# A change to a kernel

A Trainium2 kernel in Tile. Each change is traced through the code before it is run; then its result is given, and at the end why.

## The inputs

From the reference program:

~~~python
D_MODEL = 1024
BATCH = 1
SEQ = 512
DEPTH = 1
DEC_BATCH = 8
DEC_SEQ = 8
PAST_LEN = 4096
PAGE_SIZE = 128
MIX_WIDTH = 2 * D_MODEL
SSD_WIDTH = MIX_WIDTH // 2
RWKV_WIDTH = MIX_WIDTH - SSD_WIDTH
SSD_HEAD_DIM = 64
SSD_HEADS = SSD_WIDTH // SSD_HEAD_DIM
SSD_GROUPS = 2
SSD_HPG = SSD_HEADS // SSD_GROUPS
SSD_STATE = 128
SSD_CONV = 4
SSD_CHUNK = 128
SSD_CONV_DIM = SSD_WIDTH + 2 * SSD_GROUPS * SSD_STATE
RWKV_HEAD_DIM = 64
RWKV_HEADS = RWKV_WIDTH // RWKV_HEAD_DIM
DECAY_LORA = 64
AAA_LORA = 64
GATE_LORA = 128
RWKV_PROJ = 3 * RWKV_WIDTH + DECAY_LORA + AAA_LORA + GATE_LORA
IN_PROJ = SSD_WIDTH + SSD_CONV_DIM + SSD_HEADS + RWKV_PROJ
IN_SPLITS = (SSD_WIDTH, SSD_WIDTH + SSD_CONV_DIM, SSD_WIDTH + SSD_CONV_DIM + SSD_HEADS)
XBC_SPLITS = (SSD_WIDTH, SSD_WIDTH + SSD_GROUPS * SSD_STATE)
RWKV_SPLITS = (RWKV_WIDTH, 2 * RWKV_WIDTH, 3 * RWKV_WIDTH, 3 * RWKV_WIDTH + DECAY_LORA,
               3 * RWKV_WIDTH + DECAY_LORA + AAA_LORA)
PLE_DIM = 256
~~~

The reference program's inputs, by name, type and shape:

~~~text
x_prompt: float32 [1, 512, 1024]
x_sample: float32 [8, 8, 1024]
state_ssm: float32 [1, 8, 16, 64, 128]
state_conv: float32 [1, 8, 3, 1536]
state_wkv: float32 [1, 8, 16, 64, 64]
state_shift: float32 [1, 8, 1, 3328]
p_prompt: float32 [1, 1, 512, 256]
p_sample: float32 [1, 8, 8, 256]
norm_mix: float32 [1, 1024]
w_in: float32 [1, 1024, 5904]
conv_w: float32 [1, 4, 1536]
conv_b: float32 [1, 1536]
dt_bias: float32 [1, 16]
a_log: float32 [1, 16]
d_skip: float32 [1, 16]
ssd_norm: float32 [1, 1024]
shift_mu: float32 [1, 3328]
w0: float32 [1, 1024]
w2: float32 [1, 64, 1024]
a0: float32 [1, 1024]
a2: float32 [1, 64, 1024]
g2: float32 [1, 128, 1024]
k_k: float32 [1, 1024]
k_a: float32 [1, 1024]
r_k: float32 [1, 1024]
ln_x_w: float32 [1, 1024]
ln_x_b: float32 [1, 1024]
w_out: float32 [1, 2048, 1024]
norm_ffn: float32 [1, 1024]
w_gate: float32 [1, 1024, 2816]
w_up: float32 [1, 1024, 2816]
w_down: float32 [1, 2816, 1024]
norm_ple: float32 [1, 1024]
w_ple_gate: float32 [1, 1024, 1024]
w_ple_proj: float32 [1, 256, 1024]
norm_final: float32 [1024]
~~~

## The kernel

This version passes the check below. Parts that the changes do not touch are left out, as marked.

~~~python
import math
from contextlib import ExitStack
import concourse.bass as bass
import concourse.tile as tile
from concourse import mybir
from concourse.masks import make_identity
F32 = mybir.dt.float32
F32R = mybir.dt.float32r
AF = mybir.ActivationFunctionType
ALU = mybir.AluOpType
AX = mybir.AxisListType
PSUM = bass.MemoryType.PSUM
DRAM = bass.MemoryType.DRAM
P = 128
D = 1024
NT = 576
ND = 64
HALF = 288
KT = D // P
NFF = 22
C_DECAY = math.exp(-0.5)
EPS = 1e-6
GN_EPS = 64e-5
PV = {}
_at = 0
for _name, _n in (
    ("norm_mix", 8), ("shift_mu", 26), ("w0", 8), ("a0", 8), ("k_k", 8), ("k_a", 8), ("r_k", 8),
    ("ln_x_w", 8), ("ln_x_b", 8), ("conv_w", 48), ("conv_b", 12), ("d_skip", 8), ("ssd_norm", 8),
    ("norm_ffn", 8), ("norm_ple", 8), ("norm_final", 8),
):
    PV[_name] = (_at, _n)
    _at += _n
PV_COLS = _at
NSLOT = 10
SLOT = 603
RW_LORA, RW_GATE = 24, 25
G0AT = 5
NPART = 5
PLE = 0
SQP = (1, 4)
ZF = (2, 2, 1, 1)
FILL = (5, 5, 4, 4)
FP = ((1, 0, 1, 0, 1, 0, 0, 0), (1, 0, 1, 0, 1, 0, 0, 0), (1, 0, 1, 0, 1, 0, 0, 0), (1, 0, 0, 0, 1, 0, 0, 3))
def in_tiles(q):
    return [8 + 2 * q, 9 + 2 * q, 2 * q, 2 * q + 1, 16 + 2 * q, 17 + 2 * q]
CONV_BC = [8, 9, 10, 11]
CONV_X = [0, 1, 2, 3, 4, 5, 6, 7]
def projections():
    rest = [("xbc", c) for c in CONV_BC] + [("dt", 0)] + [("xbc", c) for c in CONV_X] + [("z", c) for c in range(8)]
    out = []
    for q in range(4):
        out += [(q, c) for c in in_tiles(q)]
        out += rest[:FILL[q]]
        rest = rest[FILL[q]:]
    return out + rest
def hybrid_step(ctx, tc, A):
    nc = tc.nc
    V, S, G, T = nc.vector, nc.scalar, nc.gpsimd, nc.tensor
    dbg = A.get("dbg")
    mark = A.get("mark", lambda s: None)
    cp = ctx.enter_context(tc.tile_pool(name="cp", bufs=1))
    wp = ctx.enter_context(tc.tile_pool(name="wp", bufs=2))
    xp = ctx.enter_context(tc.tile_pool(name="xp", bufs=8))
    lin = ctx.enter_context(tc.tile_pool(name="lin", bufs=2, space=PSUM))
    dp = ctx.enter_context(tc.tile_pool(name="dp", bufs=1, space=DRAM))
    uid = [0]
    def nm(s):
        uid[0] += 1
        return f"{s}_{uid[0]}"
    def act(out, in_, func=AF.Copy, scale=1.0, bias=0.0):
        S.activation(out, in_, func, bias=bias, scale=scale)
    lins, turn = [lin], [0]
    def lin_bank():
        turn[0] += 1
        return lins[turn[0] // 2 % len(lins)].tile([P, 1024], F32, tag="lin", name=nm("lin"))
    def lin_ps(off=224):
        return lin_bank()[:, off:off + NT]
    def bank(pool, tag, bufs):
        return pool.tile([P, 512], F32, tag=tag, name=nm(tag), bufs=bufs)
    HV = ((0, HALF), (HALF, NT))
    WIN = ((0, 0, 128), (1, 128, 128), (2, 256, 128), (3, 384, 128), (4, 448, 128))
    def const(name, shape, dt=F32):
        return cp.tile(shape, dt, tag=name, name=name)
    pv = const("pv", [P, PV_COLS])
    nc.sync.dma_start(pv[:], A["pv"])
    sm16 = const("sm16", [16, 2])
    nc.sync.dma_start(sm16[:], A["sm16"])
    nega = const("nega", [16, 1])
    S.activation(nega[:], sm16[:, 1:2], AF.Exp)
    V.tensor_scalar(nega[:], nega[:], -1.0, None, ALU.mult)
    def par(name, i=0):
        at, _ = PV[name]
        return pv[:, at + i:at + i + 1]
    ident = const("ident", [P, P])
    make_identity(nc, ident)
    ones = const("ones", [P, P])
    G.memset(ones[:], 1.0)
    blk = const("blk", [P, P])
    G.memset(blk[:], 0.0)
    G.memset(blk[0:64, 0:64], 1.0)
    G.memset(blk[64:128, 64:128], 1.0)
    eps_t = const("eps_t", [P, 3])
    G.memset(eps_t[:, 2:3], 0.5)
    G.memset(eps_t[:, 0:1], EPS)
    G.memset(eps_t[:, 1:2], GN_EPS)
    cen = const("cen", [P, P])
    V.scalar_tensor_tensor(cen[:], blk[:], -1.0 / 64, ident[:], ALU.mult, ALU.add)
    def keep(out, pattern, base, cm, op=ALU.is_ge):
        G.affine_select(out=out, in_=out, pattern=pattern, compare_op=op, fill=0.0, base=base,
                        channel_multiplier=cm)
    gmask = const("gmask", [P, 2, 64], mybir.dt.bfloat16)
    dgmask = const("dgmask", [P, 2, 64], mybir.dt.bfloat16)
    for m in (gmask, dgmask):
        G.memset(m[:], 1.0)
        for h in range(2):
            keep(m[h * 64:h * 64 + 64, 0, :], [[1, 64]], -1, -1)
            keep(m[h * 64:h * 64 + 64, 1, :], [[1, 64]], 0, -1)
# ... lines 118 to 122 left out
    for i in range(2):
        V.tensor_tensor(dgmask[:, i, :].rearrange("p (b t) -> p b t", b=8),
                        dgmask[:, i, :].rearrange("p (b t) -> p b t", b=8),
                        dmb[:].unsqueeze(2).to_broadcast([P, 8, 8]), ALU.mult)
    hw = const("hw", [P, 76])
    at, _ = PV["w0"]
# ... lines 129 to 140 left out
    def split(src, pool, tags, shape, lo_eng=None, hi=None, lo=None, **kw):
        hi = hi if hi is not None else pool.tile(shape, F32R, tag=tags[0], name=nm(tags[0]), **kw)
        lo = lo if lo is not None else pool.tile(shape, F32R, tag=tags[1], name=nm(tags[1]), **kw)
        act(hi[:], src)
        flip[0] += 1
        eng = lo_eng or (G if flip[0] % 2 else V)
        eng.tensor_tensor(lo[:], src, hi[:].bitcast(F32), ALU.subtract)
        return hi, lo
    def wsplit(src, n, hi=None, lo=None):
        raw = wp.tile([P, 512], F32, tag="raw", name=nm("raw"), bufs=3)
        nc.sync.dma_start(raw[:, 0:n], src)
        if hi is None:
            hi = wp.tile([P, 512], F32R, tag="whi", name=nm("whi"))
            lo = wp.tile([P, 512], F32R, tag="wlo", name=nm("wlo"))
        act(hi[:, 0:n], raw[:, 0:n])
        flip[0] += 1
        eng = G if flip[0] % 2 else V
        eng.tensor_tensor(lo[:, 0:n], raw[:, 0:n], hi[:, 0:n].bitcast(F32), ALU.subtract)
        return hi, lo
    ahead = []
    def wload(nk, hi=None, lo=None):
        if ahead:
            return ahead.pop(0)
        n = nk * P
        src = A["wts"][wat[0]:wat[0] + P * n].rearrange("(p n) -> p n", p=P)
        wat[0] += P * n
        return wsplit(src, n, hi, lo)
    def mm3(ps, whi, wlo, xhi, xlo, first, last, halves=None):
        for a, b in halves or HV:
            T.matmul(ps[:, a:b], whi, xhi[:, a:b], start=first, stop=False)
            T.matmul(ps[:, a:b], whi, xlo[:, a:b], start=False, stop=False)
            T.matmul(ps[:, a:b], wlo, xhi[:, a:b], start=False, stop=last)
    def linear(xs, ps):
        nk = len(xs)
        for k in range(0, nk, 4):
            b = min(4, nk - k)
            hi, lo = wload(b)
            for i in range(b):
                xh, xl = xs[k + i]
                mm3(ps, hi[:, i * P:(i + 1) * P], lo[:, i * P:(i + 1) * P], xh, xl, k + i == 0, k + i == nk - 1)
    def fsum(ps, w, x):
        for a, b in HV:
            T.matmul(ps[:, a:b], w, x[:, a:b], start=True, stop=True)
    mix = ExitStack()
    sp = mix.enter_context(tc.tile_pool(name="sp", bufs=1, side="right"))
    s2_ = ExitStack()
    s2 = s2_.enter_context(tc.tile_pool(name="s2", bufs=1, side="right"))
    early_ = ExitStack()
    se = early_.enter_context(tc.tile_pool(name="se", bufs=1))
    sq_ = mix.enter_context(tc.tile_pool(name="sq", bufs=1, space=PSUM))
    rmask = se.tile([P, NT], mybir.dt.bfloat16, tag="rmask", name="rmask")
# ... lines 192 to 194 left out
    sst = se.tile([P, 26, 9], F32, tag="sst", name="sst")
    nc.sync.dma_start(sst[:], A["s_shift"])
    sho = se.tile([P, 26, 9], F32, tag="sho", name="sho")
    def cx_ps():
        return bank(sq_, "cx", 2)
    def tr_ps():
        return bank(sq_, "tr", 1)
    def cb_ps():
        return bank(sq_, "cb", 1)
    def slot(name, shape=None, dt=F32):
        return se.tile(shape or [P, NT], dt, tag="s", name=nm(name), bufs=NSLOT)
    def cslot(name, shape=None, dt=F32):
        return sp.tile(shape or [P, NT], dt, tag="cv", name=nm(name), bufs=3)
    def dram(name, n, shape=(P, NT)):
        return [dp.tile(list(shape), F32, tag=f"{name}{j}", name=f"{name}_d{j}") for j in range(n)]
    part_d = dram("part", NPART)
    gate_d, yr_d, pp_d, bv_d = dram("gate", 8), dram("yr", 8), dram("pp", 8), dram("bv", 8)
    xbc_d, sz_d = dram("xbc", 12), dram("sz", 8)
    dt_d = dp.tile([16, NT], F32, tag="dt", name="dt_d")
# ... lines 214 to 216 left out
    for k in range(KT):
        x = slot("x")
        nc.sync.dma_start(x[:], A["xT"][k])
        xr.append(x)
# ... lines 221 to 223 left out
    xu = [(se, sp)[i].tile([P, KT, NT], F32R, tag=f"G{i}", name=nm("xu")) for i in range(2)]
    XU = []
# ... lines 226 to 231 left out
    for k in range(KT):
        sq = (se, sp)[k % 2].tile([P, NT], F32, tag=f"bk{k % 2}", name=nm("sq"), bufs=2)
        e = G if k in SQP else V
        if e is G:
            G.tensor_tensor(sq[:], xr[k][:], xr[k][:], ALU.mult)
# ... lines 237 to 242 left out
    r0 = sp.tile([P, NT], F32, tag="gt", name=nm("rstd"), bufs=2)
    def rstd_by_token(acc, scale, a=0, b=NT, banks=None):
# ... lines 245 to 250 left out
        rn = cp.tile([P, 5], F32, tag="rn5", name=nm("rn5"), bufs=2)
        act(rn[:, 0:len(ws)], st, AF.Sqrt, scale=scale, bias=eps_t[:, 0:1])
        V.reciprocal(rn[:, 0:len(ws)], rn[:, 0:len(ws)])
        for i, (c, p) in enumerate(ws):
            o = c + p - a
            o = banks[o // 512][:, o % 512:o % 512 + P - p] if banks else t[:, o:o + P - p]
            T.matmul(o, rn[p:P, i:i + 1].to_broadcast([P - p, P]), ident[p:P, p:P],
                     start=True, stop=True)
        return None if banks else t[:, 0:b - a]
    banks = cx_ps(), cx_ps()
    rstd_by_token(accs[V], 1.0 / D, banks=banks)
    act(r0[:, 0:512], banks[0][:])
    act(r0[:, 512:NT], banks[1][:, 0:64])
    X = []
    def norm_x(n):
        for k in range(len(X), len(X) + n):
            V.scalar_tensor_tensor(xr[k][:], xr[k][:], par("norm_mix", k), r0[:], ALU.mult, ALU.mult)
            X.append(split(xr[k][:], xp, ("xhi", "xlo"), [P, NT]))
    def shifted(c, early=False, odd=False):
        ps = lin_ps()
        if early:
            linear(XU, ps)
            u = se.tile([P, NT], F32, tag="ar", name=nm("u"), bufs=2)
# ... lines 274 to 277 left out
        t = sp.tile([P, NT], F32, tag="vo", name=nm("rw"), bufs=2) if odd else slot("rw")
# ... lines 279 to 287 left out
    def conved(c):
        ps = lin_ps()
        linear(X, ps)
        cst = se.tile([P, 27], F32, tag="cst", name=nm("cst"), bufs=2)
        nc.sync.dma_start(cst[:], A["s_conv"][:, c, :])
        cso = se.tile([P, 27], F32, tag="cso", name=nm("cso"), bufs=2)
        E = cslot("E", [P, SLOT])
# ... lines 295 to 302 left out
        h = cslot("h", [P, 600])
        w = lambda i: hw[:, 16 + 4 * c + i:17 + 4 * c + i]
        act(h[:], E[:, 0:600], AF.Identity, scale=w(0), bias=hw[:, 64 + c:65 + c])
        for i in range(1, 4):
# ... lines 307 to 314 left out
    def zed(c):
        ps = lin_ps()
        linear(X, ps)
        h = cslot("hz")
        act(h[:], ps, AF.Copy, scale=0.5)
        th = cslot("thz")
        act(th[:], ps, AF.Tanh, scale=0.5)
        V.scalar_tensor_tensor(h[:], th[:], 1.0, h[:], ALU.add, ALU.mult)
        nc.sync.dma_start(sz_d[c][:], h[:])
    def dts():
        hi, lo = wsplit(A["wdt"], P)
        ps = lin_ps()[0:16]
        for k in range(KT):
            mm3(ps, hi[:, k * 16:k * 16 + 16], lo[:, k * 16:k * 16 + 16], X[k][0], X[k][1], k == 0, k == KT - 1)
        x = cslot("dtx", [16, NT])
        act(x[:], ps, AF.Identity, bias=sm16[:, 0:1])
        e = cslot("dte", [16, NT])
        V.scalar_tensor_tensor(e[:], x[:], -1.0, x[:], ALU.mult, ALU.max)
        act(e[:], e[:], AF.Exp, scale=-1.0)
        act(e[:], e[:], AF.Ln, bias=1.0)
        V.scalar_tensor_tensor(x[:], x[:], 0.0, e[:], ALU.max, ALU.add)
        nc.sync.dma_start(dt_d[:], x[:])
    mark('lora')
    ul = shifted(RW_LORA, True)
    act(ul[0:64, :], ul[0:64, :], AF.Tanh)
    UL = split(ul[:], se, ("ulh", "ull"), [P, NT], bufs=1)
    def gate_in():
        ug = shifted(RW_GATE, True)
        act(ug[:], ug[:], AF.Tanh, scale=0.5)
        V.tensor_scalar(ug[:], ug[:], 0.5, 0.5, ALU.mult, ALU.add)
        return split(ug[:], sp, ("vo", "vo"), [P, NT], bufs=2)
    def gates(ugh):
        for h in range(2):
            gh, gl = wsplit(A["wg2"][:, h * 512:h * 512 + 512], 512)
            for jj in range(4):
                ps = lin_ps()
                mm3(ps, gh[:, jj * P:(jj + 1) * P], gl[:, jj * P:(jj + 1) * P], ugh[0], ugh[1], True, True)
                g = slot("g")
                act(g[:], ps)
                nc.sync.dma_start(gate_d[h * 4 + jj][:], g[:])
    norm_x(3)
    mark('gates')
    ugh = gate_in()
    norm_x(5)
    H = (slice(0, 64), slice(64, 128))
    jj2 = (0, 1)
    inverses = []
    for i in range(2):
        TT = (se, sp)[i].tile([P, 9, 2, 64], F32, tag=f"TT{i}", name=f"TT{i}")
        G.memset(TT[:], 0.0)
        inverses.append(TT)
    g9 = lambda t: t.rearrange("p (g t) -> p g t", g=9)
    class Quarter:
        pass
    todo = projections()
    Q = [Quarter() for _ in range(4)]
    for q, s in enumerate(Q):
        s.q, s.t = q, []
    def fill(n=1):
        for _ in range(min(n, len(todo))):
            which, c = todo.pop(0)
            mark(f'in{which}')
            if which == "xbc":
                conved(c)
            elif which == "z":
                zed(c)
            elif which == "dt":
                dts()
            else:
                Q[which].t.append(shifted(c, which == 0, which % 2 and len(Q[which].t) > 3))
    def fill_at(s, i):
        fill(FP[s.q][i])
    def fill_for(s):
        while len(s.t) < 6:
            fill()
        s.k, s.r, s.v = s.t[0:2], s.t[2:4], s.t[4:6]
    def token_sums(st, jj, sq):
        for w, a, n in WIN:
            T.matmul(st[:, w * 4 + jj * 2:w * 4 + jj * 2 + 2], sq[:, a:a + n], blk[:, 0:P:64], start=True, stop=True)
    def inv_norm(st, tag, scale, eps):
        rn = sp.tile([P, 20], F32, tag=tag, name=nm(tag), bufs=2)
        if eps:
            act(rn[:], st[:, 0:20], AF.Sqrt, scale=scale, bias=eps_t[:, 1:2])
        else:
            act(rn[:], st[:, 0:20], AF.Sqrt)
            V.tensor_scalar(rn[:], rn[:], 1e-12, None, ALU.max)
        V.reciprocal(rn[:], rn[:])
        return rn
    def by_channel(rn, jj, psum, tag):
        rnv = rn[:].rearrange("p (w h) -> p w h", w=5)[:, :, jj * 2:jj * 2 + 2].unsqueeze(3)
        if tag:
            rx = sp.tile([P, 5, 2, 64], F32, tag=tag, name=nm(tag), bufs=1)
            V.tensor_copy(rx[:], rnv.to_broadcast([P, 5, 2, 64]))
            rx4 = rx[:, 4]
        else:
            rx = slot("rx", [P, 4, 2, 64])
            V.tensor_copy(rx[:], rnv[:, 0:4].to_broadcast([P, 4, 2, 64]))
            rx4 = s2.tile([P, 2, 64], F32, tag="rx4", name=nm("rx4"))
            V.tensor_copy(rx4[:], rnv[:, 4].to_broadcast([P, 2, 64]))
        ps = psum()
        for w, a, n in WIN[:4]:
            T.matmul(ps[:, a:a + n], rx[:, w].rearrange("p a b -> p (a b)"), ident[:], start=True, stop=True)
        yield 0, 512, ps[:, 0:512]
        ps = psum()
        T.matmul(ps[:, 0:64], rx4[64:128].rearrange("p a b -> p (a b)"), ident[64:128, 64:128], start=True, stop=True)
        yield 512, NT, ps[:, 0:64]
    def prep(s):
        q = s.q
        mark(f'prep{q}')
        mid = q in (1, 2)
        s.AR = (se if mid else sp).tile([P, 2, 9, 64], F32, tag="ar" if mid else "arz", name=nm("ar"), bufs=1 + mid)
        s.G = (se, sp)[q % 2].tile([P, 9, 4, 128], F32, tag=f"G{q % 2}", name=nm("G"))
        for e in range(2):
            G.memset(s.G[H[1 - e], :, e:4:2, :], 0.0)
        s.PC = sp.tile([P, 2, 16], F32, tag="pc", name=nm("pc"), bufs=2)
        s.BK = []
        wl = wsplit(A["wl2"][:, q * 256:q * 256 + 256], 256)
        def lora(rows, jj, bias):
            ps = lin_ps()
            r = slice(rows * 64, rows * 64 + 64)
            c = slice(jj * P, jj * P + P)
            mm3(ps, wl[0][r, c], wl[1][r, c], UL[0][r, :], UL[1][r, :], True, True)
            t = slot("lo")
            act(t[:], ps, AF.Tanh, scale=0.5, bias=bias)
            return t
        st = cb_ps()
        for jj in jj2:
            j = 2 * q + jj
            sq = slot("sqk")
            act(sq[:], s.k[jj][:], AF.Square, scale=par("k_k", j))
            token_sums(st, jj, sq)
        fill_at(s, 0)
        mark(f'prep{q}')
        rn = inv_norm(st, "rn", 1.0, 0.0)
        for jj in jj2:
            j = 2 * q + jj
            k, r, v = s.k[jj], s.r[jj], s.v[jj]
            ip = lora(0, jj, hw[:, j:j + 1])
            act(ip[:], ip[:], AF.Identity, scale=0.5, bias=eps_t[:, 2:3])
            a = lora(1, jj, hw[:, 8 + j:9 + j])
            fill_at(s, 1 + 2 * jj)
            mark(f'prep{q}')
            V.tensor_tensor_scan(ip[:], rmask[:], ip[:], 0.0, ALU.mult, ALU.add)
            pb = slot("pb", [P, NT + 1])
            act(pb[:, 1:NT + 1], ip[:], AF.Exp, scale=-C_DECAY)
            act(ip[:], ip[:], AF.Exp, scale=C_DECAY)
            V.tensor_tensor(s.AR[:, jj], g9(r[:]), g9(pb[:, 1:NT + 1]), ALU.mult)
            for e in range(2):
                act(s.G[H[e], :, 2 * jj + e, 64:128], s.AR[H[e], jj])
            G.tensor_copy(s.PC[:, jj, 0:8], pb[:, 8:65:8])
            G.tensor_copy(s.PC[:, jj, 8:16], pb[:, 128:NT + 1:64])
            G.memset(pb[:, 0:65:8], 1.0)
            G.memset(pb[:, 128:NT:64], 1.0)
            kk = slot("kk")
            for a0, b0, ps in by_channel(rn, jj, cb_ps, ""):
                V.scalar_tensor_tensor(kk[:, a0:b0], k[:, a0:b0], par("k_k", j), ps, ALU.mult, ALU.mult)
            bk = (se, sp)[q % 2].tile([P, 9, 2, 64], F32, tag=f"bk{q % 2}", name=nm("bk"), bufs=2)
            V.tensor_tensor(pb[:, 0:NT], kk[:], pb[:, 0:NT], ALU.mult)
            for e in range(2):
                act(s.G[H[e], :, 2 * jj + e, 0:64], g9(pb[H[e], 0:NT]))
            V.scalar_tensor_tensor(kk[:], a[:], 1.0, kk[:], ALU.add, ALU.mult)
            act(a[:], a[:], AF.Identity, scale=hka[:, j:j + 1], bias=hka[:, 8 + j:9 + j])
            V.tensor_tensor(a[:], a[:], k[:], ALU.mult)
            for e in range(2):
                h = H[e]
                V.scalar_tensor_tensor(bk[h, :, e, :], g9(kk[h, :]), 0.5, g9(ip[h, :]), ALU.mult, ALU.mult)
                G.tensor_tensor(bk[h, :, 1 - e, :], g9(a[h, :]), g9(ip[h, :]), ALU.mult)
            V.scalar_tensor_tensor(r[:], r[:], par("r_k", j), a[:], ALU.mult, ALU.mult)
            fill_at(s, 2 + 2 * jj)
            mark(f'prep{q}')
            bps = lin_ps()
            fsum(bps, blk[:], r)
            t = slot("bv")
            V.tensor_tensor(t[:], bps, v[:], ALU.mult)
            nc.sync.dma_start(bv_d[j][:], t[:])
            s.BK.append(bk)
    def gram(s):
        mark(f'gram{s.q}')
        s.Lst = s2.tile([P, 9, 2, 64], F32, tag="Lst", name=nm("Lst"))
        for gs in ((0,), (1, 2), (3, 4), (5, 6), (7, 8)):
            n = len(gs)
            gl = slice(gs[0], gs[0] + n)
            mk = dgmask if gs[0] == 0 else gmask
            ps = lin.tile([P, 1024], F32, tag="lin", name=nm("lin"))
            for i, g in enumerate(gs):
                for jj in jj2:
                    c = (2 * i + jj) * 256
                    T.matmul(ps[:, c:c + 256], s.BK[jj][:, g].rearrange("p a t -> p (a t)"),
                             s.G[:, g, 2 * jj:2 * jj + 2, :].rearrange("p a t -> p (a t)"), start=True, stop=True)
            for e in range(2):
                pv5 = ps[:, 0:n * 512].rearrange("p (g h e a t) -> p e g h a t", g=n, h=2, e=2, a=2)[:, e]
                V.tensor_tensor(s.Lst[H[e], gl], pv5[H[e], :, :, 0, :],
                                mk[H[e], 0].unsqueeze(1).unsqueeze(1).to_broadcast([64, n, 2, 64]), ALU.mult)
                act(s.G[H[1 - e], gl, e:4:2, 0:64], pv5[H[1 - e], :, :, 0, :])
                act(s.G[:, gl, e:4:2, 64:128], pv5[:, :, :, 1, :])
            for jj in jj2:
                G.tensor_tensor(s.G[:, gl, 2 * jj:2 * jj + 2, 64:128], s.G[:, gl, 2 * jj:2 * jj + 2, 64:128],
                                mk[:, 1].unsqueeze(1).unsqueeze(1).to_broadcast([P, n, 2, 64]), ALU.mult)
            for e in range(2):
                x = H[1 - e]
                G.tensor_tensor(s.G[x, gl, e:4:2, 0:64], s.G[x, gl, e:4:2, 0:64],
                                mk[x, 0].unsqueeze(1).unsqueeze(1).to_broadcast([64, n, 2, 64]), ALU.mult)
            if gs[0] in (0, 3):
                fill_at(s, 5 if gs[0] == 0 else 6)
                mark(f'gram{s.q}')
            if gs[0] == 0:
                for e in range(2):
                    G.tensor_copy(s.G[H[e], 0, e:4:2, 0:64], s.Z[H[e], :, 0, :])
    def decayed(s):
        for jj in jj2:
            t = s.BK[jj][:, 1:9].rearrange("p g a t -> p g (a t)")
            G.tensor_tensor(t, t, s.PC[:, jj, 8:16].unsqueeze(2).to_broadcast([P, 8, P]), ALU.mult)
    def solve(s):
        q = s.q
        mark(f'solve{q}')
        Ld = dp.tile([2, 2, 18, 32, 32], F32, tag=f"Ld{q}", name=f"Ld{q}")
        s.Td = dp.tile([2, 2, 18, 32, 32], F32, tag=f"Td{q}", name=f"Td{q}")
        s.Ad = dp.tile([2, 18, 32, 32], F32, tag=f"Ad{q}", name=f"Ad{q}")
        NB = 72
        for z in range(2):
            for e in range(2):
                r0 = e * 64 + z * 32
                nc.sync.dma_start(Ld[z, e].rearrange("g s t -> s g t"),
                                  s.Lst[r0:r0 + 32, :, :, z * 32:z * 32 + 32].rearrange("s g j t -> s (g j) t"))
        L = sp.tile([NB, 32, 32], F32, tag="L", name=nm("L"))
        nc.sync.dma_start(L[:], Ld[:].rearrange("z e g s t -> (z e g) s t"))
        Tt = s2.tile([NB, 32, 32], F32, tag="Tt", name=nm("Tt"))
        V.tensor_scalar(Tt[:], L[:], -1.0, None, ALU.mult)
        V.tensor_tensor(Tt[:].rearrange("p s t -> p (s t)")[:, 0:1024:33],
                        Tt[:].rearrange("p s t -> p (s t)")[:, 0:1024:33], ones[0:NB, 0:32], ALU.add)
        tmp = s2.tile([NB, 256], F32, tag="tmp", name=nm("tmp"))
        for jx in range(1, 31):
# ... lines 547 to 554 left out
    def combine(s):
        mark(f'comb{s.q}')
        TT = s.TT = inverses[s.q % 2]
        AA = s2.tile([P, 9, 2, 32], F32, tag="AA", name=nm("AA"))
        for e in range(2):
# ... lines 560 to 563 left out
            nc.sync.dma_start(AA[e * 64:e * 64 + 32].rearrange("s g j t -> s (g j) t"),
                              s.Ad[e].rearrange("g s t -> s g t"))
        Wp = cx_ps()
        Wv = Wp[:].rearrange("p (g j t) -> p g j t", g=8, j=2)
        for g in range(1, 9):
# ... lines 569 to 573 left out
        for e in range(2):
# ... lines 575 to 577 left out
            else:
                V.tensor_scalar(AA[hi_:hi_ + 32, 1:9], Wv[hi_:hi_ + 32], -1.0, None, ALU.mult)
        Xp = cx_ps()
        Xv = Xp[:].rearrange("p (g j t) -> p g j t", g=8, j=2)
        for g in range(1, 9):
# ... lines 583 to 593 left out
    def load_states(s):
        t = sp.tile([P, 8, 2, 64], F32, tag="L", name=nm("S0"))
        nc.sync.dma_start(t[:], A["s_wkv"][s.q])
        return t
    def start_states(s):
        S0 = load_states(s)
        Zp = cb_ps()
        Zv = Zp[:, 0:256].rearrange("p (j a t) -> p j a t", j=2, a=2)
        for jj in jj2:
            for e in range(2):
                ar = s.G[H[e], 0, 2 * jj + e, :].rearrange("p (a t) -> p a t", a=2)
                for b in range(8):
                    T.matmul(Zv[H[e], jj, :, b * 8:b * 8 + 8], S0[H[e], b, jj, :], ar[:, :, b * 8:b * 8 + 8],
                             start=True, stop=True)
        s.Z = sp.tile([P, 2, 2, 64], F32, tag="Z", name=nm("Z"))
        act(s.Z[:], Zv)
    def chain(s):
        TT = s.TT
        q, AR, Gt, BK, vv, PC = s.q, s.AR, s.G, s.BK, s.v, s.PC
        mark(f'chain{q}')
        SUV = [None] * 9
        def suv(g):
            if SUV[g] is None:
                SUV[g] = sp.tile([P, 2, 2, 2, 64], F32, tag="suv", name=nm("suv"), bufs=3)
            return SUV[g]
        def vput(g, e, ps):
            h = H[1 - e]
            src = ps[h].rearrange("p (j c) -> p j c", j=2)[:, :, e * 64:e * 64 + 64]
            act(suv(g)[h, :, e, :, :], src.unsqueeze(2).to_broadcast([64, 2, 2, 64]))
        def vwin(w):
            ps = tr_ps()
            for jj in jj2:
                T.transpose(ps[:, jj * P:(jj + 1) * P], vv[jj][:, w * 64:w * 64 + 128], ident[:])
            return ps[:, 0:256]
        bkt = {}
        def bktok(g):
            ps = tr_ps()
            for jj in jj2:
                T.transpose(ps[:, jj * P:(jj + 1) * P], BK[jj][:, g].rearrange("p a t -> p (a t)"), ident[:])
            t = sp.tile([P, 2, P], F32, tag="bkt", name=nm("bkt"), bufs=2)
            act(t[:].rearrange("p a c -> p (a c)"), ps[:, 0:256])
            bkt[g] = t
        def core(g):
            sv = suv(g)
            xps = cx_ps()
            xw = xps[:].rearrange("p (j v) -> p j v", j=8)
            for jj in jj2:
                for e in range(2):
                    T.matmul(xw[H[e], jj, :], Gt[:, g, 2 * jj + e, 0:64], sv[:, jj, e, 0, :], start=True, stop=True)
            xs = sp.tile([P, 2, 64], F32, tag="xs", name=nm("xs"), bufs=2)
            act(xs[:], xw[:, 0:2, :])
            ups = cx_ps()
            uw = ups[:].rearrange("p (j v) -> p j v", j=8)
            for jj in jj2:
# ... lines 648 to 651 left out
        def outp(g):
            sv = suv(g)
            ops = cx_ps()
            ow = ops[:].rearrange("p (j t) -> p j t", j=8)
            for jj in jj2:
                for e in range(2):
                    rho = s.Z[H[e], jj, 1, :] if g == 0 else AR[H[e], jj, g]
                    T.matmul(ow[H[e], jj, :], sv[H[e], jj, e, 0, :], rho, start=True, stop=False)
                    T.matmul(ow[H[e], jj, :], sv[:, jj, e, 1, :], Gt[:, g, 2 * jj + e, 64:128], start=False, stop=True)
            act(AR[:, :, g], ow[:, 0:2, :])
        def prompt_state(g):
            sv = suv(g)
            dps = cx_ps()
            dw = dps[:].rearrange("p (j v) -> p j v", j=8)
            for jj in jj2:
# ... lines 667 to 670 left out
            if g == 8:
                so = sp.tile([P, 2, 64], F32, tag="xs", name=nm("so"), bufs=2)
# ... lines 673 to 679 left out
                nc.sync.dma_start(A["o_wkv_p"][q], so[:])
        def sampled():
            S0 = load_states(s)
            bktok(0)
            core(0)
            sv = suv(0)
            for jj in jj2:
                dps = cx_ps()
                for e in range(2):
                    um = sp.tile([P, 8, 64], F32, tag="gt", name=nm("um"), bufs=2)
                    G.tensor_tensor(um[:], sv[:, jj, e, 1, :].unsqueeze(1).to_broadcast([P, 8, 64]),
                                    dmb[:].unsqueeze(2).to_broadcast([P, 8, 64]), ALU.mult)
                    T.matmul(dps[H[e], :], bkt[0][:, jj, e * 64:e * 64 + 64], um[:].rearrange("p b v -> p (b v)"),
                             start=True, stop=True)
                V.tensor_tensor(S0[:, :, jj, :], dps[:].rearrange("p (b v) -> p b v", b=8), S0[:, :, jj, :], ALU.add)
                G.tensor_tensor(S0[:, :, jj, :], S0[:, :, jj, :], PC[:, jj, 0:8].unsqueeze(2).to_broadcast([P, 8, 64]),
                                ALU.mult)
            nc.sync.dma_start(A["o_wkv_s"][q], S0[:])
            outp(0)
        edge = tr_ps()
        for jj in jj2:
            T.matmul(edge[H[1], jj * P:jj * P + 64], vv[jj][H[0], 0:64], ident[H[0], 0:64], start=True, stop=True)
            T.matmul(edge[H[0], jj * P + 64:jj * P + 128], vv[jj][H[1], 512:576], ident[H[1], 64:128],
                     start=True, stop=True)
        vlast = sp.tile([64, 2, 64], F32, tag="vl", name=nm("vl"))
        act(vlast[:], edge[0:64, 0:256].rearrange("p (j c) -> p j c", j=2)[:, :, 64:128])
        for e in range(2):
            G.memset(suv(1)[H[e], :, e, 0, :], 0.0)
        vput(0, 0, edge[:, 0:256])
        w = vwin(0)
        vput(1, 0, w)
        vput(0, 1, w)
        for e in range(2):
            G.tensor_copy(suv(0)[H[e], :, e, 0, :], ident[H[e], H[e]].unsqueeze(1).to_broadcast([64, 2, 64]))
        for g in range(1, 9):
            if g < 8:
                w = vwin(g)
                vput(g + 1, 0, w)
                vput(g, 1, w)
            else:
                act(suv(8)[0:64, :, 1, :, :], vlast[:].unsqueeze(2).to_broadcast([64, 2, 2, 64]))
            bktok(g)
            core(g)
            prompt_state(g)
            outp(g)
            if g == 1:
                sampled()
    YR = []
    def gate_bonus(j):
        if j < 6:
            gt, y = (sp.tile([P, NT], F32, tag="gt", name=nm(n), bufs=2)[:] for n in ("gt", "bvl"))
        else:
            t = sp.tile([P, 2, NT], F32, tag="bk1", name=nm("gb"), bufs=2)
            gt, y = t[:, 0], t[:, 1]
        nc.sync.dma_start(gt, gate_d[j][:])
        nc.sync.dma_start(y, bv_d[j][:])
        return gt, y
    def head_norm(s, ahead=()):
        q = s.q
        mark(f'gn{q}')
        st = tr_ps()[:, 0:20]
        Oc = []
        for jj in jj2:
            o = s.AR[:, jj].rearrange("p g t -> p (g t)")
            sq = sp.tile([P, NT], F32, tag="gt", name=nm("gsq"), bufs=2)
            for a, b in HV:
                pp = cx_ps()
                T.matmul(pp[:, 0:HALF], cen[:], o[:, a:b], start=True, stop=True)
                V.tensor_copy(o[:, a:b], pp[:, 0:HALF])
                act(sq[:, a:b], pp[:, 0:HALF], AF.Square)
            token_sums(st, jj, sq)
            Oc.append(o)
        rn = inv_norm(st, "gnr", 1.0 / 64, GN_EPS)
        for jj in jj2:
            j = 2 * q + jj
            o = Oc[jj]
            gt, y = ahead.pop(0) if ahead else gate_bonus(j)
            for a, b, ps in by_channel(rn, jj, cx_ps, "rxg"):
                V.scalar_tensor_tensor(o[:, a:b], o[:, a:b], par("ln_x_w", j), ps, ALU.mult, ALU.mult)
            (V if q == 3 else G).tensor_tensor(y, y, o, ALU.add)
            V.scalar_tensor_tensor(y, y, par("ln_x_b", j), gt, ALU.add, ALU.mult)
            if q < 3:
                nc.sync.dma_start(yr_d[j][:], y)
            else:
                YR.append(split(y, xp, ("xhi", "xlo"), [P, NT], lo_eng=G))
            if dbg:
                nc.sync.dma_start(A["d_yr"][j], y)
    def inverse(s):
        solve(s)
        fill_at(s, 7)
        combine(s)
    for s in Q:
        if s.q == 0:
            fill(2)
            gates(ugh)
        fill_for(s)
        prep(s)
        start_states(s)
        gram(s)
        decayed(s)
        if s.q < 3:
            inverse(s)
            chain(s)
            head_norm(s)
    while todo and todo[0][0] != "z":
        fill()
    nc.sync.dma_start(A["o_shift"], sho[:])
    early_.close()
    mix2 = ExitStack()
    me = mix2.enter_context(tc.tile_pool(name="me", bufs=1, reuse_waits="tile"))
    EARLY = ("r16", "bc", "xs", "tk", "Bt", "CBm", "CBd", "k4", "al", "dr", "DEC", "idr", "cmask")
    late = []
    def mt(name, shape, tag=None, bufs=1, dt=F32):
        tag = tag or name
        return (me if tag in EARLY else late[0] if tag == "xe" else late[1]).tile(shape, dt, tag=tag, name=nm(name), bufs=bufs)
    def r_ps():
        return bank(late[2], "r", 1)
    def y_ps():
        return bank(late[2], "y", 1)
    def d_ps():
        return bank(late[2], "d", 2)
    SW = ((0, 64), (64, 128), (192, 128), (320, 128), (448, 128))
    n4 = [0]
    def k4(name, shape, dt=F32):
        n4[0] += 1
        soon = (n4[0] - 1) % 9 < 5
        return mt(name, shape, tag="k4" if soon else "k4z", bufs=5 if soon else 4, dt=dt)
    def ple_proj():
        mark('ple_proj')
        PT = []
        for k in range(2):
            t = cslot("pt") if PLE == 0 else mt("yl", [P, NT], bufs=2)
            nc.sync.dma_start(t[:], A["pT"][k])
            PT.append(split(t[:], xp, ("xhi", "xlo"), [P, NT]))
        for c2 in range(4):
            hi, lo = wload(4)
            for i in range(2):
                c = 2 * c2 + i
                ps = lin_ps()
                for k in range(2):
                    o = (2 * i + k) * P
                    mm3(ps, hi[:, o:o + P], lo[:, o:o + P], PT[k][0], PT[k][1], k == 0, k == 1)
                t = cslot("pp") if PLE == 0 else mt("yl", [P, NT], bufs=2)
                act(t[:], ps)
                nc.sync.dma_start(pp_d[c][:], t[:])
    h16 = lambda t: t.rearrange("p (h v) -> p h v", v=64)
    def ssd():
        mark('ssdload')
        xs, BC = [], []
        dt = mt("dt", [16, NT], tag="r16", bufs=4)
        nc.sync.dma_start(dt[:], dt_d[:])
        for c in CONV_BC:
            t = mt("bc", [P, NT], bufs=4)
            nc.sync.dma_start(t[:], xbc_d[c][:])
            BC.append(t)
# ... lines 835 to 839 left out
        BT, CT = BC[0:2], BC[2:4]
# ... lines 841 to 846 left out
        idr = mt("idr", [16, 16], dt=F32R)
        act(idr[:], ident[0:16, 0:16])
        cmask = mt("cmask", [P, P])
        G.memset(cmask[:], 1.0)
# ... lines 851 to 857 left out
        de = smask
        V.tensor_tensor(de[:, 0:64].rearrange("p (b t) -> p b t", b=8), al[:, 4:12].unsqueeze(2).to_broadcast([16, 8, 8]),
                        ac[:, 0:64].rearrange("p (b t) -> p b t", b=8), ALU.subtract)
        V.tensor_tensor(de[:, 64:NT].rearrange("p (b t) -> p b t", b=4), al[:, 0:4].unsqueeze(2).to_broadcast([16, 4, 128]),
                        ac[:, 64:NT].rearrange("p (b t) -> p b t", b=4), ALU.subtract)
        act(de[:], de[:], AF.Exp)
        tk = mt("tk", [P, 5, 3, 16])
        big = lin_bank()
        ps = big[:, 0:512]
        for w, (a, m) in enumerate(SW):
            for i, src in enumerate((dt, ac, de)):
                o = (3 * w + i) * 16
                T.transpose(ps[0:m, o:o + 16], src[:, a:a + m], ident[0:16, 0:16])
        V.tensor_copy(tk[0:64, 0].rearrange("p a b -> p (a b)"), ps[0:64, 0:48])
        V.tensor_copy(tk[:, 1:5].rearrange("p w a b -> p (w a b)"), ps[:, 48:240])
        ach, acl = split(ac[:], me, ("r16", "r16"), [16, NT], lo_eng=V, bufs=4)
        dr = mt("dr", [16, 12, 16])
        V.tensor_tensor(dr[:], ident[0:16, 0:16].unsqueeze(1).to_broadcast([16, 12, 16]),
                        al[:].unsqueeze(2).to_broadcast([16, 12, 16]), ALU.mult)
        ps = big[:, 512:1024]
        T.matmul(ps[:, 0:192], ones[0:16, :], dr[:].rearrange("p a b -> p (a b)"), start=True, stop=True)
        DEC = mt("DEC", [P, 12, 16])
# ... lines 880 to 884 left out
        for w in (1, 2, 3, 4, 0):
# ... lines 886 to 888 left out
            for g in range(2):
                T.transpose(ps[0:m, g * P:g * P + P], BT[g][:, a:a + m], ident[:])
            act(Bt[0:m, w, :], ps[0:m, 0:256])
            ps = big[:, 512:1024]
            for g in range(2):
                T.matmul(ps[0:m, g * m:g * m + m], BT[g][:, a:a + m], CT[g][:, a:a + m], start=True, stop=True)
            if w:
                V.tensor_tensor(CBm[:, :, w - 1, :], ps[:, 0:256].rearrange("p (g q) -> p g q", g=2),
                                cmask[:].unsqueeze(1).to_broadcast([P, 2, P]), ALU.mult)
            else:
                V.tensor_tensor(CBd[:], ps[0:64, 0:128].rearrange("p (g q) -> p g q", g=2),
                                dgmask[0:64, 1, :].unsqueeze(1).to_broadcast([64, 2, 64]), ALU.mult)
        yield
        for w in (1, 2, 3, 4, 0):
# ... lines 903 to 907 left out
            for h in range(2):
                ps = big[:, h * 512:h * 512 + 512]
                c = slice(h * 512, h * 512 + 512)
                for i in range(4):
                    T.transpose(ps[0:m, i * P:i * P + P], xs[4 * h + i][:, a:a + m], ident[:])
                V.tensor_tensor(h16(xt[0:m, c]), h16(ps[0:m, :]),
                                tk[0:m, w, 0, h * 8:h * 8 + 8].unsqueeze(2).to_broadcast([m, 8, 64]), ALU.mult)
                G.tensor_tensor(h16(xe[0:m, c]), h16(xt[0:m, c]),
                                tk[0:m, w, 2, h * 8:h * 8 + 8].unsqueeze(2).to_broadcast([m, 8, 64]), ALU.mult)
            if w:
                if w == 3:
# ... lines 919 to 922 left out
                for g in range(2):
# ... lines 924 to 926 left out
                    if w > 1:
                        G.tensor_tensor(h16(hn[:, c]), h16(hin[-1][:, c]),
                                        DEC[:, w - 1, g * 8:g * 8 + 8].unsqueeze(2).to_broadcast([P, 8, 64]), ALU.mult)
                        V.tensor_tensor(hn[:, c], hn[:, c], ps[:], ALU.add)
                    else:
# ... lines 932 to 941 left out
        def sampled_start():
            mark('ssddec')
            for h2 in range(2):
                R = d_ps()
# ... lines 946 to 951 left out
                hs = slice(8 * h2, 8 * h2 + 8)
                V.tensor_tensor(wd[:, hs], R3[0:64], tk[0:64, 0, 1, hs].unsqueeze(2).to_broadcast([64, 8, 64]),
                                ALU.subtract)
                act(cd[:, hs], R3, AF.Exp)
            V.tensor_scalar(wd[:], wd[:], 0.0, None, ALU.min)
            act(wd[:], wd[:], AF.Exp)
            for g in range(2):
                hs = slice(8 * g, 8 * g + 8)
                V.tensor_tensor(wd[:, hs], wd[:, hs], CBd[:, g].unsqueeze(1).to_broadcast([64, 8, 64]), ALU.mult)
                G.tensor_tensor(cd[:, hs], cd[:, hs], CT[g][:, 0:64].unsqueeze(1).to_broadcast([P, 8, 64]), ALU.mult)
            yd = d_ps()
            for h in range(16):
# ... lines 964 to 966 left out
        def sampled(b):
# ... lines 968 to 978 left out
            for g in range(2):
                c = slice(g * 512, g * 512 + 512)
                G.tensor_tensor(h16(hd[:, c]), h16(hd[:, c]),
                                DEC[:, 4 + b, g * 8:g * 8 + 8].unsqueeze(2).to_broadcast([P, 8, 64]), ALU.mult)
                ps = d_ps()
                T.matmul(ps[:], bm[:, g * P:g * P + P], xed[0:64, c], start=True, stop=True)
                V.tensor_tensor(hd[:, c], hd[:, c], ps[:], ALU.add)
            nc.sync.dma_start(A["o_ssm_s"][b], hd[:])
        def prompt(j):
# ... lines 988 to 990 left out
            for e in range(2):
                h = 2 * j + e
                R = r_ps()
# ... lines 994 to 1050 left out
    YS = []
# ... lines 1052 to 1055 left out
    late.append(mix2.enter_context(tc.tile_pool(name="mf", bufs=1, reuse_waits="tile")))
# ... lines 1057 to 1064 left out
    def y_part(j, t):
        nc.sync.dma_start(t[:], yr_d[j][:])
        YR.append(split(t[:], xp, ("xhi", "xlo"), [P, NT], lo_eng=G))
# ... lines 1068 to 1070 left out
    mark('woutR')
    for c in range(NPART):
        ps = lin_ps()
        linear(YR[0:6], ps)
# ... lines 1075 to 1081 left out
    hp = ctx.enter_context(tc.tile_pool(name="hp", bufs=8, side="right", reuse_waits="tile"))
    late.append(mix2.enter_context(tc.tile_pool(name="mz", bufs=1, side="right", reuse_waits="tile")))
    late.append(mix2.enter_context(tc.tile_pool(name="ps2", bufs=1, space=PSUM, reuse_waits="tile")))
    hs = [None] * 8
    def residual(c, ps, src):
        h = hp.tile([P, NT], F32, tag="h", name=nm("h"))
        xl = mt("yl", [P, NT], bufs=2)
        nc.sync.dma_start(xl[:], src)
        V.tensor_tensor(h[:], ps, xl[:], ALU.add)
        hs[c] = h
    for _ in steps:
        pass
    for c in range(NPART, 8):
        mark('woutR')
        if c == PLE > 0:
            ple_proj()
            mark('woutR')
        ps = lin_ps()
# ... lines 1100 to 1103 left out
    def after(c, h, gname, pool, tag, bufs, state):
        t = pool.tile([P, NT], F32, tag=tag, name=nm("hg"), bufs=bufs)
        V.tensor_scalar(t[:], h[:], par(gname, c), None, ALU.mult)
        state["x"].append(split(t[:], xp, ("xhi", "xlo"), [P, NT]))
        sq = pool.tile([P, NT], F32, tag=tag, name=nm("hsq"), bufs=bufs)
        act(sq[:], h[:], AF.Square)
        if c:
            (V if c == 7 else G).tensor_tensor(sq[:], sq[:], state["acc"][:], ALU.add)
        state["acc"] = sq
    def rstd_of(state):
        r = hp.tile([P, NT], F32, tag="rstd", name=nm("rstd"), bufs=1)
        act(r[:], rstd_by_token(state["acc"], 1.0 / D))
        return r
    mark('woutS')
    st = {"x": []}
    for c in range(8):
        ps = lin_ps()
        if c < NPART:
            linear(YR[6:8] + YS, ps)
            residual(c, ps, part_d[c][:])
# ... lines 1124 to 1133 left out
    fp = ctx.enter_context(tc.tile_pool(name="fp", bufs=1, reuse_waits="tile"))
    lins.append(ctx.enter_context(tc.tile_pool(name="lin2", bufs=2, space=PSUM, reuse_waits="tile")))
    def ft(name, bufs=9):
        return fp.tile([P, NT], F32, tag="f", name=nm(name), bufs=bufs)
    XF = st["x"]
    AF2 = []
    for f in range(NFF):
        ps = lin_ps()
# ... lines 1142 to 1145 left out
        ps = lin_ps()
# ... lines 1147 to 1151 left out
        ps = lin_ps()
# ... lines 1153 to 1159 left out
    XF = st["x"]
    WP, PL = [], []
    for c in range(8):
        pl = fp.tile([P, NT], F32, tag=f"a{'hl'[c // 6]}{16 + c % 6}", name=nm("pl"))
        nc.sync.dma_start(pl[:], pp_d[c][:])
        PL.append(pl)
    for a, b in ((0, 320), (320, NT)):
        n = b - a
        acc = None
        for c in range(8):
            if a == 0:
                WP.append([wload(4, *(fp.tile([P, 512], F32R, tag=f"a{p}{2 * c + i}", name=nm("wp")) for p in "hl"))
# ... lines 1172 to 1193 left out
        ps = rstd_by_token(acc, 1.0 / D, 0, n)
# ... lines 1195 to 1204 left out
def pack(inp):
# ... lines 1206 to 1208 left out
    def cm(a, n=None):
        return np.ascontiguousarray(a.reshape(-1, P, *a.shape[1:]).swapaxes(0, 1))
# ... lines 1211 to 1242 left out
    def put(w, ks, cs):
        k = len(ks)
        b = w.reshape(-1, P, w.shape[1])[ks, :, cs * P:cs * P + P]
        blocks.append(np.ascontiguousarray(b.swapaxes(0, 1)).reshape(-1))
    def put_tile(w, k0, nk, c):
        k = 0
        while k < nk:
            b = min(4, nk - k)
            put(w, list(range(k0 + k, k0 + k + b)), c)
            k += b
# ... lines 1253 to 1255 left out
    for which, c in projections():
# ... lines 1257 to 1260 left out
    if PLE == 0:
        blocks.append(np.ascontiguousarray(plp).reshape(-1))
    for c in range(NPART):
        put_tile(wo, 8, 6, c)
    for c in range(NPART, 8):
        if c == PLE > 0:
            blocks.append(np.ascontiguousarray(plp).reshape(-1))
# ... lines 1268 to 1271 left out
    for c in range(8):
        put_tile(wos if c < NPART else wo, 0, 10 if c < NPART else 8, c)
    for c in range(NFF):
        put_tile(wg, 0, 8, c)
# ... lines 1276 to 1282 left out
SHAPES = {
# ... lines 1284 to 1286 left out
NAMES = ("xT", "pT", "pv", "sm16", "s_shift", "s_conv", "s_ssm", "s_wkv", "wl2", "wg2", "wdt", "wts")
def kernel(**inputs):
# ... lines 1289 to 1293 left out
    A = {}
    for name in NAMES:
        a = arrays[name]
        A[name] = nc.dram_tensor(name, a.shape, mybir.dt.from_np(a.dtype), kind="ExternalInput").ap()
    for name, shape in SHAPES.items():
        A[name] = nc.dram_tensor(name, shape, F32, kind="ExternalOutput").ap()
# ... lines 1300 to 1305 left out
    cv = r["o_conv"].transpose(2, 1, 0).reshape(9, 3, 1536)
    sp = r["o_ssm_p"].reshape(P, 16, 64).transpose(1, 2, 0)
    ss = r["o_ssm_s"].reshape(8, P, 16, 64).transpose(0, 2, 3, 1)
    kp = r["o_wkv_p"].reshape(4, 2, 64, 2, 64).transpose(0, 3, 1, 4, 2).reshape(16, 64, 64)
    ks = r["o_wkv_s"].reshape(4, 2, 64, 8, 2, 64).transpose(3, 0, 4, 1, 5, 2).reshape(8, 16, 64, 64)
    c = np.ascontiguousarray
    return (
        c(y[ND:].reshape(1, 512, D)), c(y[:ND].reshape(8, 8, D)),
        c(sp.reshape(1, 1, 16, 64, P)), c(cv[8:].reshape(1, 1, 3, 1536)), c(kp.reshape(1, 1, 16, 64, 64)),
        c(sh[8:].reshape(1, 1, 1, 3328)),
        c(ss.reshape(1, 8, 16, 64, P)), c(cv[:8].reshape(1, 8, 3, 1536)), c(ks.reshape(1, 8, 16, 64, 64)),
# ... lines 1317 to 1319 left out
~~~

## The check

Each version is built for the chip and then run in the instruction-level simulator with its race detector on. The run must end, and the outputs must be finite and agree with the reference within bounds. A version can fail by a data race, a semaphore race, a deadlock, NaN or inf, wrong values, a read of memory that it has not written, or a refusal by the build. The simulator fills memory that was never written with NaN and refuses most reads of bytes that still belong to an earlier tile. Tile gives a tile its slot at its first write; tiles of one tag take their slots in the order in which the code first writes them, while other ready work may be reordered; a deadlock over slots is found when the kernel is built.

## Change 1, to the kernel above

~~~diff
--- before.py
+++ after.py
@@ -35,7 +35,7 @@
 SLOT = 603
 RW_LORA, RW_GATE = 24, 25
 G0AT = 5
-NPART = 5
+NPART = 1
 PLE = 0
 SQP = (1, 4)
 ZF = (2, 2, 1, 1)
@@ -400,23 +400,14 @@
             V.tensor_scalar(rn[:], rn[:], 1e-12, None, ALU.max)
         V.reciprocal(rn[:], rn[:])
         return rn
-    def by_channel(rn, jj, psum, tag):
-        rnv = rn[:].rearrange("p (w h) -> p w h", w=5)[:, :, jj * 2:jj * 2 + 2].unsqueeze(3)
-        if tag:
-            rx = sp.tile([P, 5, 2, 64], F32, tag=tag, name=nm(tag), bufs=1)
-            V.tensor_copy(rx[:], rnv.to_broadcast([P, 5, 2, 64]))
-            rx4 = rx[:, 4]
-        else:
-            rx = slot("rx", [P, 4, 2, 64])
-            V.tensor_copy(rx[:], rnv[:, 0:4].to_broadcast([P, 4, 2, 64]))
-            rx4 = s2.tile([P, 2, 64], F32, tag="rx4", name=nm("rx4"))
-            V.tensor_copy(rx4[:], rnv[:, 4].to_broadcast([P, 2, 64]))
+    def by_channel(rn, jj, psum):
+        rx = lambda w, p=0: rn[p:P, w * 4 + jj * 2:w * 4 + jj * 2 + 2].unsqueeze(2).to_broadcast([P - p, 2, 64])
         ps = psum()
         for w, a, n in WIN[:4]:
-            T.matmul(ps[:, a:a + n], rx[:, w].rearrange("p a b -> p (a b)"), ident[:], start=True, stop=True)
+            T.matmul(ps[:, a:a + n], rx(w), ident[:], start=True, stop=True)
         yield 0, 512, ps[:, 0:512]
         ps = psum()
-        T.matmul(ps[:, 0:64], rx4[64:128].rearrange("p a b -> p (a b)"), ident[64:128, 64:128], start=True, stop=True)
+        T.matmul(ps[:, 0:64], rx(4, 64), ident[64:128, 64:128], start=True, stop=True)
         yield 512, NT, ps[:, 0:64]
     def prep(s):
         q = s.q
@@ -466,7 +457,7 @@
             G.memset(pb[:, 0:65:8], 1.0)
             G.memset(pb[:, 128:NT:64], 1.0)
             kk = slot("kk")
-            for a0, b0, ps in by_channel(rn, jj, cb_ps, ""):
+            for a0, b0, ps in by_channel(rn, jj, cb_ps):
                 V.scalar_tensor_tensor(kk[:, a0:b0], k[:, a0:b0], par("k_k", j), ps, ALU.mult, ALU.mult)
             bk = (se, sp)[q % 2].tile([P, 9, 2, 64], F32, tag=f"bk{q % 2}", name=nm("bk"), bufs=2)
             V.tensor_tensor(pb[:, 0:NT], kk[:], pb[:, 0:NT], ALU.mult)
@@ -754,7 +745,7 @@
             j = 2 * q + jj
             o = Oc[jj]
             gt, y = ahead.pop(0) if ahead else gate_bonus(j)
-            for a, b, ps in by_channel(rn, jj, cx_ps, "rxg"):
+            for a, b, ps in by_channel(rn, jj, cx_ps):
                 V.scalar_tensor_tensor(o[:, a:b], o[:, a:b], par("ln_x_w", j), ps, ALU.mult, ALU.mult)
             (V if q == 3 else G).tensor_tensor(y, y, o, ALU.add)
             V.scalar_tensor_tensor(y, y, par("ln_x_b", j), gt, ALU.add, ALU.mult)
~~~

### Trace

1. Hunks, in the order of the diff.
   - `NPART = 5` becomes `NPART = 1`. This touches the DRAM list `part_d`, the two `woutR` loops, the `woutS` branch, and the order of blocks in `pack`.
   - `by_channel` loses `tag`, `rnv`, the `rx` tile (tag `s` in `se` or `rxg` in `sp`) and the `rx4` tile (in `s2`), plus their vector copies. Both matmuls now take a stride-0 view of `rn` as the stationary operand.
   - The call in `prep` drops `""`.
   - The call in `head_norm` drops `"rxg"`.

2. Does the new view index the same values? Before, `rnv` was `rn` seen as (w=5, h=4), columns `jj * 2:jj * 2 + 2`. Stationary column a·64+b for window w was therefore rn[p, 4w+2jj+a].
   - Now `rn[p:P, w * 4 + jj * 2:w * 4 + jj * 2 + 2].unsqueeze(2).to_broadcast([P - p, 2, 64])` has the same element at (p, a, b).
   - First trip, w=0, jj=0: columns 0:2. Middle, w=2, jj=1: 10:12. Last, w=4, jj=1: 18:20, inside the tile's 20 columns.
   - For w=4 the old code took `rx4[64:128]`; the new one takes `rx(4, 64)`, rows 64 to 127, 64 rows against `ident[64:128, 64:128]`.
   - The values are identical on every window.

3. Are all those bytes of `rn` written first? `token_sums` fills `st[:, w*4+jj*2 : +2]` for five windows of 128 tokens and both jj, so columns 0 to 19 on 128 partitions. `inv_norm` writes `rn[:]` whole with `act(rn[:], st[:, 0:20], ...)`, then `V.reciprocal(rn[:], rn[:])`. The matmul names the same tile, so the dependence from VectorE to TensorE is tracked on it. The removed copies carried the old wait; a direct one replaces it. No unwritten byte is read.

4. Can TensorE take a stride-0 stationary operand? The passing code does it in `rstd_by_token`: `T.matmul(o, rn[p:P, i:i + 1].to_broadcast([P - p, P]), ident[p:P, p:P], ...)`, in fp32, at a partition offset. The new operand differs in one respect: its free part is two dims, steps 1 and 0, counts 2 and 64.
   - The Trainium skill's SBUF page describes an operand as one start address with `step_elem`/`num_elem` pairs in a 4-D layout, each later dim stepping along the partition. Partition dim plus (1,2) and (0,64) fits that encoding.
   - The columns number 128, matching the 128 partitions of `ps[:, a:a + n]`.
   - Both operands are fp32 in SBUF. In the last matmul both start at partition 64, so the row position agrees.
   - What remains is whether the builder of `matmul` counts stationary columns over all free dims. The printed code always flattens stationary tiles with `rearrange`, so no printed line shows a two-dim stationary operand. The moving side has one: `ar[:, :, b * 8:b * 8 + 8]`. No refusal follows from a printed line; this is a leftover uncertainty.

5. Does `unsqueeze(2)` work on this slice? `rn[p:P, c:c+2]` is 2-D and becomes [P−p, 2, 1], then broadcasts its last dim to 64. The same idiom stands in `al[:, 4:12].unsqueeze(2).to_broadcast([16, 8, 8])`. In the lambda, `p` and `w` are parameters, and the first call `rx(w)` uses p=0, giving 128 rows.

6. Does removing tiles upset slot order? Tag `s` had, within one jj of `prep`, first writes of two `lo` tiles, `pb`, `rx`, `kk`, then `bv`. Now it has the two `lo` tiles, `pb`, `kk`, `bv`, still in code order, with one fewer claimant of 10 slots. No release depended on `rx` except the matmuls after it. `rxg` had bufs=1 and `rx4` one slot; both go entirely.
   - `rn` and `gnr` are held until the matmuls instead of until the copies. Each tag has bufs=2 and one tile per quarter. The quarter's second jj reads `rn` last, before the next quarter's `inv_norm` in code order. So a waiting `inv_norm` waits only on earlier work: no cycle.

7. Do the PSUM banks change? `psum()` is still called twice per `by_channel`, `cb` with one buffer and `cx` with two, in the same order. In `prep`, `st` in `cb` is read by `inv_norm` before the next `cb_ps()`. In `head_norm`, `st` sits in `tr`, apart from `cx`. Each matmul has `start=True, stop=True` on disjoint columns of its bank, so a later zero-region clear removes only bits and not the earlier window's data, and nothing accumulates onto it.

8. Does NPART=1 keep the weight stream in step? Kernel: c=0 consumes `linear(YR[0:6], ps)`, 6 tiles; `woutS` takes `YR[6:8] + YS`, 10 tiles for c<1. `pack`: `put_tile(wo, 8, 6, c)` for c in range(1), then `put_tile(wos if c < NPART else wo, 0, 10 if c < NPART else 8, c)`.
   - For c=1 the middle loop starts at `range(NPART, 8)` in both places; its body is left out in both (1100 to 1103 and 1268 to 1271).
   - For c=7, `woutS` takes 8 tiles on the pack side; the kernel's else branch is left out.
   - The count per column is 6+10=16 for c=0. The 8 tiles in `woutS` for c≥1 imply 8 in the middle loop, unseen.
   - `c == PLE > 0` is false throughout with PLE=0, so `ple_proj` is unaffected by the longer loop.

9. `part_d` has one entry. It is read only as `part_d[c][:]` under `c < NPART`, so index 0. Its write lies in the left-out lines 1075 to 1081, presumably under the same loop; not guessed further.

10. Could the `hp` tiles run out? Tag `h` has 8 buffers. Columns 1 to 7 would be created in the middle loop and column 0 by the printed `residual(c, ps, part_d[c][:])`: eight tiles in total, none needing a ninth. `yl` has two slots, each `xl` released after its add.

11. Does a shorter first loop starve the generator? If steps of `ssd` are advanced inside the left-out lines, fewer would run there. But `for _ in steps: pass` drains the remainder after `mz` and `ps2` are open, before the second loop and before `woutS` uses `YS`. Later running finds more pools available, not fewer. A dependence on a particular c in lines 1075 to 1081 cannot be ruled out, nor shown.

12. Space: three tiles vanish and DRAM shrinks by four buffers; nothing grows.

13. Weighing. No certain fault was met. The riskiest new access is the two-dim stride-0 stationary operand; the broadcast one in `rstd_by_token` and the operand encoding support it, with the builder's shape test as the residual danger. Second is a left-out line tied to NPART, countered by the loops and `pack` reading the same constant. The forecast is a pass; a refusal by the build would be the first thing to appear otherwise.

Verdict before the run: it passes the check (chance of passing: 82 in 100).

### Result

The version was refused by the build.

~~~text
AssertionError: matmul: the stationary operand (lhsT) lowers to [[20, 128], [1, 2], [0, 64]], which must be a [K, M] pattern with exactly one free dimension (got 3 dims including the partition dim); slice or rearrange lhsT so its free dims merge (the compiler back end: "RHS AP can only have one free dimension")
  line 1293, in kernel: hybrid_step(ctx, tc, A)
  line 767, in hybrid_step: prep(s)
  line 460, in prep: for a0, b0, ps in by_channel(rn, jj, cb_ps):
  line 407, in by_channel: T.matmul(ps[:, a:a + n], rx(w), ident[:], start=True, stop=True)
~~~

## Trying a fix

The builder allows lhsT one free dim, and line 407 passes `rx(w)`. Its pattern is `rn`, row step 20 over 128 partitions, then `[1, 2]` for the two heads and `[0, 64]` for the broadcast. Steps 1 and 0 cannot merge, whereas the removed `rx` tile was dense and its `rearrange` merged them. Step 4 left this point open. The change's lambda with `unsqueeze(2)` causes it, and `rx(4, 64)` would be refused next. A repair needs one pattern per head: one column of `rn` broadcast to 64, as `rstd_by_token` broadcasts one to `P`, written to output partitions `H[e]`. Restoring the copies would also build, but would undo the change. The other printed stationary operands have one free dim or are flattened.

~~~diff
--- before.py
+++ after.py
@@ -402,11 +402,13 @@
         return rn
     def by_channel(rn, jj, psum):
-        rx = lambda w, p=0: rn[p:P, w * 4 + jj * 2:w * 4 + jj * 2 + 2].unsqueeze(2).to_broadcast([P - p, 2, 64])
+        rx = lambda w, e, p=0: rn[p:P, w * 4 + jj * 2 + e:w * 4 + jj * 2 + e + 1].to_broadcast([P - p, 64])
         ps = psum()
         for w, a, n in WIN[:4]:
-            T.matmul(ps[:, a:a + n], rx(w), ident[:], start=True, stop=True)
+            for e in range(2):
+                T.matmul(ps[H[e], a:a + n], rx(w, e), ident[:], start=True, stop=True)
         yield 0, 512, ps[:, 0:512]
         ps = psum()
-        T.matmul(ps[:, 0:64], rx(4, 64), ident[64:128, 64:128], start=True, stop=True)
+        for e in range(2):
+            T.matmul(ps[H[e], 0:64], rx(4, e, 64), ident[64:128, 64:128], start=True, stop=True)
         yield 512, NT, ps[:, 0:64]
     def prep(s):
~~~

Each stationary operand now has the single free dim [0, 64], and the two heads fill all 128 output partitions. The halves lie in different quadrants, so neither `start=True` touches the other's bits. `core` and the `edge` matmuls already write 64-partition halves from 128 and 64 rows. No tile or bank is added. What remains is a second fault hidden by the refusal, most likely in left-out lines that depend on `NPART = 1`; a pass is still the likelier outcome. Chance of passing: 80 in 100.

The patched version passed the check.

The run confirms that one repeated column per head is accepted as `lhsT` and that `NPART = 1` passes beside it; the patched version was not run on a chip. The patch cures the fault for the check and keeps both parts of the change: no copy returns. It gives up the single matmul per window, so `by_channel` issues ten matmuls instead of five. The hidden second fault that the forecast allowed for did not appear. Restoring the copies would have undone only the `by_channel` part of the change; `NPART = 1` would have stayed.

## Why change 1 failed

The deciding rule is the builder's, stated in its refusal: the free dims of a stationary operand must merge into one. Two dims with counts above 1, as here, merge only if the outer step equals the inner count times the inner step. The broadcast inner dim here has step 0 and the outer dim, over two different columns of `rn`, has step 1, so the two do not merge.

Before the change, `V.tensor_copy(rx[:], ...)` protected these lines. It wrote the repeats out as real elements, with steps 64 and 1, and the same held for `rx4[64:128]`.

On a chip. The build refuses this version, so no program exists and nothing reaches a chip.

The trace in hindsight. Step 4 raised the right question, leaned the wrong way on it and left it as a leftover uncertainty. "Partition dim plus (1,2) and (0,64) fits that encoding" holds for the general operand format, but that format is not the rule for the stationary operand. The step also offered `rn[p:P, i:i + 1].to_broadcast([P - p, P])` as precedent, yet that view is one column repeated, a single free dim of step 0. The patched version uses exactly that form. The moving `ar[:, :, b * 8:b * 8 + 8]` says nothing about `lhsT`.

Step 4's "always flattens stationary tiles with `rearrange`" is also inexact: slices such as `sq[:, a:a + n]` need no flattening. The stronger fact is that, before the change, every printed stationary operand had one free dim, and multi-dim ones were flattened. The old code even copied `rnv` into a dense tile first.

Step 13 then counted the encoding as support, although it named this operand as the riskiest access. The steps that found the values unchanged (2) and the `NPART` loops in step with `pack` (8) hold.

To carry over. When a change gives a matmul a new view as the stationary operand, broadcast or not, write out its step and count pairs and check that the free dims merge into one. A precedent with a single broadcast column does not cover two columns each repeated; one matmul per column does fit it.
